# A change to a kernel

A Trainium2 kernel in Tile. Each change is traced through the code before it is run; then its result is given, and at the end why.

## The inputs

From the reference program:

~~~python
D_MODEL = 1024
BATCH = 1
SEQ = 1024
DEPTH = 1
CHUNK = 64
N_ATTN_HEADS = 8
HEAD_DIM = 64
ATTN_WIDTH = N_ATTN_HEADS * HEAD_DIM
CONV_GROUPS = 8
CONV_WIDTH_CH = 512
CONV_K = 3
Q_BLOCK = 128
FFN_HIDDEN = int(math.ceil(8 * D_MODEL / 3 / 256) * 256)
RMS_EPS = 1e-6
_COLS = [ATTN_WIDTH, ATTN_WIDTH, ATTN_WIDTH, N_ATTN_HEADS,
         CONV_WIDTH_CH, CONV_WIDTH_CH, CONV_WIDTH_CH,
         D_MODEL, D_MODEL]
IN_COLS = sum(_COLS)
_SPLITS = list(np.cumsum(_COLS)[:-1])
kernel_name = "hybrid_shortconv_fox_sandwich_block"
_drawn_inputs = setup_inputs
def setup_inputs(seed: int = 0) -> dict:
    key = jax.random.key(seed)
    ks = jax.random.split(key, 12)
    f32 = jnp.float32
    def nrm(k, shape, fan_in):
        return jax.random.normal(k, shape, f32) * (fan_in ** -0.5)
    def gain(k):
        return 1.0 + 0.05 * jax.random.normal(k, (DEPTH, D_MODEL), f32)
    return {
        "x": jax.random.normal(ks[0], (BATCH, SEQ, D_MODEL), f32),
        "norm_mix_pre": gain(ks[1]),
        "norm_mix_post": gain(ks[2]),
        "w_in": nrm(ks[3], (DEPTH, D_MODEL, IN_COLS), D_MODEL),
        "b_f": 2.0 + 0.5 * jax.random.normal(ks[4], (DEPTH, N_ATTN_HEADS), f32),
        "conv_w": nrm(ks[5], (DEPTH, CONV_K, CONV_WIDTH_CH), CONV_K),
        "w_branch": nrm(ks[6], (DEPTH, 2, ATTN_WIDTH, D_MODEL), ATTN_WIDTH),
        "w_out": nrm(ks[7], (DEPTH, D_MODEL, D_MODEL), D_MODEL),
        "norm_ffn_pre": gain(ks[8]),
        "norm_ffn_post": gain(ks[9]),
        "w_gate_up": nrm(ks[10], (DEPTH, D_MODEL, 2 * FFN_HIDDEN), D_MODEL),
        "w_down": nrm(ks[11], (DEPTH, FFN_HIDDEN, D_MODEL), FFN_HIDDEN),
    }
def setup_inputs(seed=0):
    import zlib
    import numpy as np
    out = dict(_drawn_inputs(seed))
    spreads = {}
    factors = {}
    for name, (base, spread) in spreads.items():
        noise = np.random.default_rng([zlib.crc32(name.encode()), seed]).standard_normal(out[name].shape)
        drawn = base * np.exp(spread * noise) if base else spread * noise
        out[name] = __import__('jax').numpy.asarray(drawn.astype(out[name].dtype))
    for name, factor in factors.items():
        out[name] = (out[name] * factor).astype(out[name].dtype)
    return out
~~~

## The kernel

This version passes the check below. Parts that the changes do not touch are left out, as marked.

~~~python
from collections import defaultdict, deque
from contextlib import ExitStack
from types import SimpleNamespace
import concourse.bass as bass
import concourse.tile as tile
from concourse import mybir
from concourse.masks import make_identity, make_upper_triangular
from concourse._compat import with_exitstack
F32 = mybir.dt.float32
F32R = mybir.dt.float32r
AF = mybir.ActivationFunctionType
ALU = mybir.AluOpType
PSUM = bass.MemoryType.PSUM
DRAM = bass.MemoryType.DRAM
P = 128
S = 1024
D = 1024
KT = D // P
ST = S // P
NC = 512
H = 8
# ... lines 22 to 27 left out
EPS = 1e-6
ROOT = 1.0 / 32
# ... lines 30 to 33 left out
VF = AW + H
# ... lines 35 to 38 left out
def block_kernel(
# ... lines 40 to 42 left out
    norm_mix_pre: bass.AP,
    norm_mix_post: bass.AP,
    w_in: bass.AP,
    b_f: bass.AP,
# ... lines 47 to 54 left out
):
    n1, n2 = slice(0, NC), slice(NC, S)
    engines = ("tensor", "vector", "scalar", "gpsimd", "sync")
    strict = [()]
    class InOrder:
        def __init__(self, name):
            self.name, self.engine = name, getattr(bass_nc, name)
        def __getattr__(self, name):
            def call(*args, **kw):
                ins = getattr(self.engine, name)(*args, **kw)
                if self.name in strict[0] and ins is not None:
# ... lines 66 to 78 left out
    def pool(name, bufs=1, side="left", space=None):
        kw = dict(name=name, bufs=bufs)
        if space is not DRAM:
            kw["reuse_waits"] = "tile"
        if space is not None:
            kw["space"] = space
        else:
            kw["side"] = side
        stack = ExitStack()
        ctx.callback(stack.close)
        return stack.enter_context(tc.tile_pool(**kw)), stack.close
    def f32(ap):
        return ap.bitcast(F32)
# ... lines 92 to 95 left out
    def mul(o, a, b):
        nc.vector.tensor_tensor(o, a, b, op=ALU.mult)
    def copy(o, a):
        nc.scalar.activation(o, a, AF.Copy)
    def split(hi, lo, src):
        copy(hi, src)
        sub(lo, src, f32(hi))
    def mm3(ps, a, b, start, stop, **kw):
        ah, al = a
        bh, bl = b
        nc.tensor.matmul(ps, ah, bh, start=start, stop=False, **kw)
        nc.tensor.matmul(ps, ah, bl, start=False, stop=False, **kw)
        nc.tensor.matmul(ps, al, bh, start=False, stop=stop, **kw)
    cpool, _ = pool("const")
    stat, _ = pool("stat", 4, side="right")
    dpool, _ = pool("dram", space=DRAM)
    c_dram = dpool.tile([H, S], F32, name="c_dram")
    v_dram = dpool.tile([S, AW], F32, name="v_dram")
    x2_dram = dpool.tile([S, D], F32, name="x2_dram")
    qk_dram = [dpool.tile([2, P, S], F32, name=f"qk_dram{j}") for j in range(4)]
    ya_dram = [dpool.tile([P, S], F32, name=f"ya_dram{m}") for m in range(4)]
    a_dram = {
        o: [dpool.tile([2, P, NC], F32, name=f"a_dram{o}{g}") for g in range(NG)]
        for o in ("A11", "A12", "A22", "S1", "S2", "S3", "S4")
    }
    pre_dram = [dpool.tile([2, P, NC], F32, name=f"pre_dram{f}") for f in range(NPRE)]
    ri_dram = [dpool.tile([2, S], F32, name=f"ri_dram{j}") for j in range(4)]
    wt_dram = [dpool.tile([2, 4, P, 2, NC], F32, name=f"wt_dram{n}") for n in range(2)]
    w22_dram = dpool.tile([2, 4, P, NC], F32, name="w22_dram")
    sg_dram = [dpool.tile([2, P, S], F32, name=f"sg_dram{d}") for d in range(8)]
    cw = cpool.tile([P, 3, 4], F32, name="cw")
    bf = cpool.tile([P, H], F32, name="bf")
    ff = cpool.tile([P, ST, H], F32, name="ff")
    gcol = cpool.tile([P, KT], F32, name="gcol")
    ident = cpool.tile([P, P], F32, name="ident")
    make_identity(bass_nc, ident)
# ... lines 132 to 144 stand in the diff
        return g
    def st_tile(name, w=1):
        return stat.tile([P, w], F32, tag=name, name=name)
    def rms_scale(ms, plus=EPS, tile_=st_tile, w=1, between=None):
        va = ms
        if plus is not None:
            va = tile_("va", w)
            nc.gpsimd.tensor_scalar(va, ms, plus, None, op0=ALU.add)
        r1 = tile_("r1", w)
        nc.gpsimd.tensor_tensor(r1, va, power[:, :w], op=ALU.pow)
        if between:
            between()
        return r1
    def with_eps(o, a, b):
        nc.vector.scalar_tensor_tensor(o, a, EPS, b, op0=ALU.add, op1=ALU.add)
    zp, z_close = pool("z", side="right")
    def z_tile(name, dt=F32, w=S):
        return zp.tile([P, S], dt, tag="z", name=name, bufs=2)[:, :w]
    h_pool, h_close = pool("h1", side="right")
    def h_pair(name, shape):
        return [h_pool.tile(shape, F32R, name=f"{name}{t}") for t in "hl"]
    hB11 = h_pair("hB11", [P, 4, NC])
    hT12 = h_pair("hT12", [P, 2, 4, NC])
    hB21 = h_pair("hB21", [P, 4, NC])
    hT34 = h_pair("hT34", [P, 2, 4, NC])
    hB22 = h_pair("hB22", [P, 4, NC])
    ax, ax_close = pool("ax", side="right")
# ... lines 172 to 182 stand in the diff
        return ap.tile([P, NC + P], F32, tag="b12", name="b12", bufs=2)
    def load_wv():
        k = len(wrs)
        if k < 4:
            wr = ax.tile([P, VF], F32, tag="wr", name="wr", bufs=4)
        else:
            wr = b12_tile()[:, :VF] if k < 6 else z_tile("wr", w=VF)
# ... lines 190 to 206 stand in the diff
        return av.tile([P, VF], F32, tag="vs", name="vs", bufs=2)
# ... lines 208 to 215 stand in the diff
        for _ in range(n):
            nc.tensor.matmul(
# ... lines 218 to 234 stand in the diff
        return xt, hn, ssq
# ... lines 236 to 264 stand in the diff
        def high(self, q):
# ... lines 266 to 274 stand in the diff
                hh, hl = (t[:, :, ss] for t in hb_)
                split(hh, hl, tps[q])
                ops.append((hh, hl))
            def rest():
                for q in range(2):
                    copy(hraw[:, 4 * q : 4 * q + 4, ss], tps[q])
            return ops, rest
        b12 = b12_tile()[:, :NC].rearrange("p (a b) -> p a b", b=P)
        b12h = ap.tile([P, 4, P], F32R, tag="b12h", name="b12h", bufs=2)
        b12l = ap.tile([P, 4, P], F32R, tag="b12l", name="b12l", bufs=2)
        split(b12h, b12l, tps[0])
        bot = [t[:, :, ss] for t in hB22]
        split(*bot, tps[1])
        copy(b12, tps[0])
        def rest():
            t12, t34 = (
                z_tile(n).rearrange("p (t k s) -> p t k s", t=2, k=4) for n in ("t12", "t34")
            )
            sub(t12[:, 0], b12, hraw[:, 0:4, ss])
            sub(t12[:, 1], tps[1], t12[:, 0])
            sub(t34[:, 0], tps[1], b12)
            sub(t34[:, 1], hraw[:, 4:8, ss], t12[:, 1])
            split(*(t[:, :, :, ss] for t in hT12), t12)
            split(*(t[:, :, :, ss] for t in hT34), t34)
        return [(b12h, b12l), bot], rest
    hv = VF // 2
    class Parts:
        def __init__(self, ops):
            self.ops, self.seen = ops, 0
            self.pv = psa.tile([P, 2, NC], F32, tag="pv", name="pv", bufs=2)
        def run(self, what, *ks):
            a, w = {"hh": (0, wvh), "lh": (1, wvh), "hl": (0, wvl)}[what]
            for k in ks:
                self.seen += 1
                for n in range(2):
                    nc.tensor.matmul(
                        self.pv[:, n, :hv], self.ops[k // 4][a][:, k % 4, :],
                        w[:, k, n * hv : (n + 1) * hv],
                        start=self.seen == 1, stop=self.seen == 3 * KT,
                    )
    def v_tile(st, ops):
        pv = psa.tile([P, 2, NC], F32, tag="pv", name="pv", bufs=2)
        for k in range(KT):
            src = ops[k // 4]
            for n in range(2):
                cs = slice(n * hv, (n + 1) * hv)
                mm3(
                    pv[:, n, :hv],
                    (src[0][:, k % 4, :], src[1][:, k % 4, :]),
                    (wvh[:, k, cs], wvl[:, k, cs]),
                    k == 0,
                    k == KT - 1,
# ... lines 327 to 444 stand in the diff
        if st + 1 < ST:
            cur = turn(st + 1, hn)
        if st + 2 < ST:
            hn = norm(st + 2)
        if st + 3 == ST:
            ax_close()
            w0, w0_close = pool("w0", side="right")
            def w0_tile(tag, dt=F32R):
                return w0.tile([P, KT, P], dt, tag=tag, name=tag, bufs=1)
            r0, h0, l0 = w0_tile("r0", F32), w0_tile("h0"), w0_tile("l0")
            nc.sync.dma_start(r0, win[:, C_Q : C_Q + P].rearrange("(k p) m -> p k m", p=P))
            split(h0, l0, r0)
        if st > 2:
            v_tile(st, ops)
            rest()
        else:
            v2 = Parts(ops)
            for q in range(2):
# ... lines 463 to 468 stand in the diff
    wpool, _ = pool("w")
    def flat(t):
        return t.rearrange("p a b -> p (a b)")
    def kblk(t):
        return t.rearrange("p (a b) -> p a b", b=P)
    def wtile(tag, bufs, dt=F32, shape=(P, KT, P)):
        return wpool.tile(list(shape), dt, tag=tag, name=tag, bufs=bufs)
    def raw_t():
        return wtile("raw", 3)
    def hi_t():
        return wtile("hi", 4, F32R)
    def lo_t():
        return wtile("lo", 3, F32R)
    def s4_t():
        return wtile("s4", 1, F32, (P, 4, P))
    def s4h_t():
        return wtile("s4h", 2, F32R, (P, 4, P))
    def s4l_t():
        return wtile("s4l", 2, F32R, (P, 4, P))
    def kmaj(src):
        return src.rearrange("(k p) m -> p k m", p=P)
    LO, UP = slice(0, 4), slice(4, 8)
    def prep_first(src1, there=None):
        if there is None:
# ... lines 493 to 495 left out
            split(h1, l1, r1)
        else:
            r1, h1, l1 = there
        return dict(A11=(h1[:, LO], l1[:, LO]), A12=(h1[:, UP], l1[:, UP])), r1
    def rest_steps(src2, r1):
# ... lines 501 to 505 left out
        s2, s3 = sx[:, LO], sx[:, UP]
# ... lines 507 to 509 left out
        sub(s2, s1, a11)
        s4 = s4_t()
        sub(s4, a12, s2)
        yield
        hx, lx = hi_t(), lo_t()
        split(hx, lx, sx)
        yield
        h2, l2 = hi_t(), lo_t()
        split(h2, l2, r2)
        yield
        h4, l4 = s4h_t(), s4l_t()
        split(h4, l4, s4)
        yield dict(
# ... lines 523 to 526 left out
    def prep_rest(src2, r1):
# ... lines 528 to 531 left out
        s2, s3 = sx[:, LO], sx[:, UP]
# ... lines 533 to 535 left out
        sub(s2, s1, a11)
        hx, lx = hi_t(), lo_t()
        split(hx, lx, sx)
        h2, l2 = hi_t(), lo_t()
        split(h2, l2, r2)
        s4 = s4_t()
        sub(s4, a12, s2)
        h4, l4 = s4h_t(), s4l_t()
        split(h4, l4, s4)
        return dict(
# ... lines 546 to 556 left out
    def bank(psp, name):
        return psp.tile([P, NC], F32, tag="mm", name=name)
    def prod(ps, w, b, first):
        (ah, al), (bh, bl) = w, b
        kw = {} if first else dict(skip_group_check=True)
        for k in range(4):
            mm3(
# ... lines 564 to 568 left out
                **kw,
# ... lines 570 to 572 left out
    def strassen_first(w, hb, psp, tmp):
# ... lines 574 to 576 left out
        copy(p1, b1)
        prod(b1, w["A12"], hb[B21], False)
        return b1, p1
    def strassen(w, hb, psp, tmp, p1=None, steps=None):
        def add_(*args):
            if steps is None:
# ... lines 583 to 588 left out
        if p1 is None:
# ... lines 590 to 592 left out
            copy(p1, b1)
# ... lines 594 to 600 left out
        if b1 is not None:
# ... lines 602 to 610 left out
    def wo_steps(k):
        both = []
        for tag, row in (("r0", k), ("l0", k + 4)):
            t = w0_tile(tag, F32)
            nc.sync.dma_start(flat(t), wout_d[row * P : (row + 1) * P, :])
            both.append(flat(t).rearrange("p (a b) -> p a b", a=2))
        yield
        a, b = both
# ... lines 619 to 629 left out
        for n, t in enumerate(both):
            yield
            h = flat(w0_tile("h0")).rearrange("p (a b) -> p a b", a=2)
            copy(h, t)
# ... lines 634 to 639 left out
    class Pairs:
        def __init__(self, srcs, prep=None):
            self.srcs = deque(srcs)
            self.q = deque()
            self.prep = prep or prep_pair
        def fill(self, n):
            while self.srcs and len(self.q) < n:
                self.q.append(self.prep(*self.srcs.popleft()))
        def get(self, n=2):
            self.fill(n)
            return self.q.popleft()
        def later(self):
            src1, src2 = self.srcs.popleft()
# ... lines 653 to 666 left out
    pad(t0_, 32, "pad_t")
# ... lines 668 to 680 left out
    def forget_sums():
# ... lines 682 to 686 left out
        nc.vector.scalar_tensor_tensor(na, ff, -1.0, ff, op0=ALU.mult, op1=ALU.min)
# ... lines 688 to 704 left out
        for st in range(1, ST):
            add(pre[:, st, :], pre[:, st - 1, :], logf[:, st - 1, :])
        return logf, pre
    def forget_store(logf, pre):
        cps = bank(psm, "cps")[:, : ST * H].rearrange("p (s h) -> p s h", s=ST)
        nc.tensor.matmul(cps, tri, logf, start=True, stop=False)
        nc.tensor.matmul(cps, ones, pre, start=False, stop=True)
        nc.vector.tensor_copy(cs_, cps.rearrange("p s h -> p h s"))
        ctp = bank(psm, "ctp")[:, :P]
        nc.tensor.transpose(ctp[: H * ST, :], cs_.rearrange("p h s -> p (h s)"), ident)
# ... lines 715 to 717 left out
    def cb_of(j, e, again=False):
        key = j, e, again
        if key not in cbs:
            if j % 2 and not again:
                cbs[key] = t1.tile([P, S], F32, tag="cb", name="cb", bufs=2)
            else:
                cbs[key] = rows4[:, e]
            nc.sync.dma_start(cbs[key], c_dram[2 * j + e].partition_broadcast(P))
        return cbs[key]
    cbs, qks, stacks, vs_, rsums = {}, {}, {}, {}, {}
    def k_load(j):
        kl = flat(lo_t()) if j % 2 else z_tile("kl", F32R)
        nc.sync.dma_start(f32(kl), qk_dram[j][1])
        qks[j] = [None, kl]
    def q_load(j):
        qks[j][0] = flat(raw_t()) if j else z_tile("q0")
# ... lines 734 to 736 left out
    def split_q(j, c):
        qq, (qh, ql, _, _) = qks[j][0], stacks[j]
        nc.scalar.activation(qh[:, c], qq[:, c], AF.Copy, scale=-0.125)
        return lambda: nc.vector.scalar_tensor_tensor(
            ql[:, c], qq[:, c], -0.125, f32(qh[:, c]), op0=ALU.mult, op1=ALU.subtract
        )
    def split_k(j, c):
        _, _, kh, kl = stacks[j]
        copy(kh[:, c], f32(kl[:, c]))
        if c.stop == S:
            return lambda: sub(kl, f32(kl), f32(kh))
    def load_v(j):
        if j:
            t = t1.tile([P, ST, P], F32, tag="v", name="v", bufs=2)
        else:
            t = z_tile("v0").rearrange("p (s c) -> p s c", c=P)
# ... lines 753 to 758 left out
    def qk_joined(j, i, s):
        qh, ql, kh, kl = stacks[j]
        sps_ = [pss.tile([P, 2, NC], F32, tag="S", name="sp", bufs=2) for _ in range(2)]
        both = [x.rearrange("p b k -> p (b k)") for x in sps_]
        w, n = (s + 1) * P, (i + 1) * P
        for x, o, k0, k1 in ((s, 0, 0, w), (i, w, 0, NC - w), (i, w, NC - w, n)):
            qi = slice(x * P, (x + 1) * P)
            for m, (q_, k_) in enumerate(((qh, kh), (qh, kl), (ql, kh))):
                for e in range(2):
                    r = slice(e * HD, (e + 1) * HD)
                    nc.tensor.matmul(
                        both[e][:, o + k0 : o + k1], q_[r, qi], k_[r, k0:k1],
                        start=(m == 0), stop=(m == 2),
                    )
        return [x[:, w : w + n] for x in both], [x[:, :w] for x in both]
    def qk(j, i):
# ... lines 775 to 778 left out
        parts = [(0, n // 2), (n // 2, n)] if wide else [(0, n)]
        qi = slice(i * P, (i + 1) * P)
        for b, (k0, k1) in enumerate(parts):
            for x, (q_, k_) in enumerate(((qh, kh), (qh, kl), (ql, kh))):
                for e in range(2):
                    r = slice(e * HD, (e + 1) * HD)
# ... lines 785 to 802 left out
    def mask_of(t, i):
        j = steps[t][0]
        if j < 3 and i < 2:
            for e in range(2):
# ... lines 807 to 809 left out
                b = slice(i * P, (i + 1) * P)
# ... lines 811 to 815 left out
    def p_tile(t, e):
        if (t, e) not in ps_:
            if t == 1:
                ps_[t, e] = flat(wtile("sx", 1) if e else raw_t())
            else:
                ps_[t, e] = (
                    t1.tile([P, S], F32, tag="p", name="pt", bufs=2) if t % 2 else rows4[:, 2 + e]
# ... lines 823 to 827 left out
    def row_max(t, i, e):
# ... lines 829 to 832 left out
        pt, nm = p_cols(t, i, e), st_tile("nm")
# ... lines 834 to 837 left out
        nc.vector.tensor_tensor_reduce(
            *args, 1.0, 3e38, op0=ALU.add, op1=ALU.min, accum_out=nm
        )
        nms[t, i, e] = nm
    def expo(t, i, e):
        c = e * ST + i
        pt = p_cols(t, i, e)
        nc.scalar.activation(
            pt, pt, AF.Exp, bias=nms.pop((t, i, e)), scale=-1.0,
            accum_out=rsums[steps[t][0]][:, c : c + 1],
        )
    def turn_bank(t, e, half, engine):
# ... lines 850 to 853 left out
        if (t, e) not in ptTs:
            ptTs[t, e] = (
                t1.tile([P, ST, P], F32, tag="pT", name="ptT", bufs=4)
# ... lines 857 to 859 left out
        if (t, e, half) == (NU - 1, 1, 0):
            tps = kblk(pst.tile([P, NC], F32, tag="mb", name="tps"))
        else:
            tps = pss.tile([P, 4, P], F32, tag="T", name="tps", bufs=2)
        for k in ks:
            nc.tensor.transpose(
                tps[:, k - ks[0], :], ps_[t, e][:, k * P : (k + 1) * P], ident
            )
        o, a = ptTs[t, e][:, ks[0] : ks[-1] + 1, :], tps[:, : len(ks), :]
        def drain():
            if engine == "ACT":
                copy(o, a)
# ... lines 872 to 887 left out
    def last_pair(w):
# ... lines 889 to 892 left out
        all_ = slice(0, S)
        mask_of(0, 7)
        nc.scalar.activation(warm, ones[:, 0:1], AF.Exp)
        pr(ma, "A11", B11, True)
        copy(c21, ma)
# ... lines 898 to 936 left out
    h1b = [hB11, hB21, hB22]
    for hh, hl in (hT12, hT34):
        h1b += [(hh[:, b], hl[:, b]) for b in range(2)]
    for ij, (kind, j, _, _) in enumerate(jobs):
# ... lines 941 to 944 left out
        if ij < 2:
            if ij == 0:
# ... lines 947 to 952 left out
                firsts = []
                for n, (w, _) in enumerate(heads):
# ... lines 955 to 959 left out
                    copy(p1, b1)
# ... lines 961 to 963 left out
                    firsts.append((c11, p1, b2))
                next(rest0)
                rest0 = next(rest0)
                for c11, p1, b2 in firsts:
# ... lines 968 to 970 left out
            (w, r1), (c11, p1, _) = heads[ij], firsts[ij]
            w = {**w, **(prep_rest(wcols(jobs[ij][3]), r1) if ij else rest0)}
            if ij == 1:
                pairs.q.append(pairs.prep(*pairs.srcs.popleft()))
# ... lines 975 to 993 left out
        if kind == "qk":
            so = c11
            if ij > 1:
                so = pp.tile([P, NC], F32, tag="so", name="so")
                copy(so, c11)
            for r, c, t in ((0, n1, so), (0, n2, c12), (1, n1, c21), (1, n2, c22)):
                nc.gpsimd.dma_start(qk_dram[j][r, :, c], t)
        elif kind == "z":
            zt = z_tile("zt")
            mul(zt[:, n1], c21, c11)
            mul(zt[:, n2], c12, c22)
            zts[j] = zt
        elif kind == "gb":
            for m, parts in ((j, (c11, c12)), (j + 1, (c21, c22))):
                zt = zts.pop(m)
                for n in range(2):
                    o = n * NC
                    ot = pp.tile([P, NC], F32, tag="so", name="ot")
                    nc.scalar.activation(
                        ot, zt[:, o : o + NC], AF.Copy, scale=cw[:, 2, m : m + 1]
                    )
                    for t in (1, 0):
                        lag = 2 - t
                        c = slice(0 if n else lag, NC)
                        nc.vector.scalar_tensor_tensor(
                            ot[:, c], zt[:, o + c.start - lag : o + NC - lag],
                            cw[:, t, m : m + 1], ot[:, c], op0=ALU.mult, op1=ALU.add,
                        )
                    mul(ot, ot, parts[n])
                    nc.gpsimd.dma_start(ya_dram[m][:, o : o + NC], ot)
        else:
# ... lines 1025 to 1031 left out
            for r, c, t in ((0, n1, so), (0, n2, c12), (1, n1, c21), (1, n2, c22)):
# ... lines 1033 to 1037 left out
    um = um_pool.tile([P, KT, S], F32, name="um")
# ... lines 1039 to 1042 left out
    def halves_of(n, name="y"):
        return [
            yq.tile([P, 4, NC], F32R, tag=f"y{t}{n}", name=f"{name}{t}{n}", bufs=1) for t in "hl"
# ... lines 1046 to 1049 left out
    t1, t1_close = pool("att1")
    for _ in range(2):
        t1.tile([P, S], F32, tag="p", name="pt", bufs=2)
    strict[0] = engines
    yas = {}
    def load_ya(n, m):
# ... lines 1056 to 1058 left out
        for x in range(2):
            nc.sync.dma_start(yr[:, x], ya_dram[m + x][:, (n1, n2)[n]])
            yas[n, m + x] = yr[:, x]
    def halve(hi, lo, src):
        copy(hi, src)
        return lambda: sub(lo, src, f32(hi))
    def split_ya(n, m):
        yh, yl = ya2[n]
        return halve(yh[:, m, :], yl[:, m, :], yas.pop((n, m)))
# ... lines 1068 to 1073 left out
    def load_sg(d):
        for n, ns in enumerate((n1, n2)):
            sgs[d, n] = sg_tile()
            nc.sync.dma_start(sgs[d, n], sg_dram[d][0][:, ns])
    def split_wa(d):
        wh, wl = s4h_t(), s4l_t()
        r, was[d] = was[d], (wh, wl)
        return halve(wh, wl, r)
    def branch_a(d, n, psp, tag):
        ns = (n1, n2)[n]
# ... lines 1084 to 1087 left out
        wh, wl = was[d]
        for k in range(4):
            mm3(
                ps, (wh[:, k, :], wl[:, k, :]), (ya2[n][0][:, k, :], ya2[n][1][:, k, :]),
# ... lines 1092 to 1102 left out
    def inverse(j, part=None):
        n = ST if part is None else ST // 2
        o = (part or 0) * n
        invs[j] = st_tile("ri", 2 * ST)[:, : 2 * n].rearrange("p (e i) -> p e i", e=2)
# ... lines 1107 to 1109 left out
    def inverse_rows(j, psp, tag, bufs=1, part=None):
        n = ST if part is None else ST // 2
        o = slice((part or 0) * n * P, ((part or 0) + 1) * n * P)
        tr = psp.tile([P, 4, P], F32, tag=tag, name="tr", bufs=bufs)[: 2 * n, 0, :]
        nc.tensor.transpose(tr, invs[j].rearrange("p e i -> p (e i)"), ident)
        def drain():
            rT = t1.tile([2 * ST, P], F32, tag="rT", name="rT", bufs=2)[: 2 * n]
# ... lines 1117 to 1121 left out
            rb = tp_.tile([P, S], F32, tag="rb", name="rb", bufs=1)[:, : n * P]
            for e in range(2):
                nc.sync.dma_start(
                    rb[e * HD : (e + 1) * HD, :], ri_dram[j][e, o].partition_broadcast(HD)
                )
            if part is None:
                rbs[j, 0], rbs[j, 1] = rb[:, n1], rb[:, n2]
            else:
                rbs[j, part] = rb
        return drain
    po = [None]
    def pv_pair(t):
# ... lines 1134 to 1137 left out
        for i in rows_:
# ... lines 1139 to 1151 left out
            if i in end:
                parts = [(i, 0, 4)]
                if j < 3:
                    parts = [(1, 0, 4)] if i else [(5, 0, 3), (0, 3, 1)]
                for i0, a0, m in parts:
                    o = yb[:, j, i0 * P : (i0 + m) * P].rearrange("p (a b) -> p a b", a=m)
                    copies.append((o, po[0][:, a0 : a0 + m, :]))
        return lambda: [copy(*c) for c in copies]
    def divide(j, n):
        ns = (n1, n2)[n]
# ... lines 1162 to 1176 left out
    def split_wb(k):
        wbh.append(flat(hi_t()))
        wbl.append(z_tile("wbl", F32R) if k == 1 else flat(lo_t()))
# ... lines 1180 to 1183 left out
    for j, parts in (
        (1, ((2, "k", n1), (2, "k", n2), (3, "q", n2), (5, "q", n1))),
        (2, ((7, "k", n1), (8, "k", n2), (8, "q", n2), (10, "q", n1))),
        (3, ((12, "k", n1), (13, "q", n1), (13, "k", n2), (15, "q", n2))),
    ):
        cuts[parts[0][0]].append(do(qk_tiles, j))
        for t, what, c in parts:
# ... lines 1191 to 1195 left out
    for d, t in enumerate((5, 7, 10, 12, 14, 17, 20, 22)):
        cuts[t].append(do(split_wa, d))
    for k, t in enumerate((17, 19, 21, 22)):
# ... lines 1199 to 1203 left out
    for d, t in enumerate((2, 5, 7, 10, 12, 14, 17, 20)):
        at[t].append(do(load_wa, d))
    for d, t in enumerate((3, 5, 9, 11, 13, 15, 18, 21)):
# ... lines 1207 to 1211 left out
    for t, (j, part) in rows.items():
        at[t - 1].append(do(inverse, j, part))
        for n in range(2) if part is None else ():
# ... lines 1215 to 1219 left out
    for t in range(2, NU + 2):
        turned = None
# ... lines 1222 to 1226 left out
        if t == NU:
            early = [m for m in (next(fill) for _ in range(units.pop(t))) if m]
        if 5 < t <= NU:
            po_copy = pv_pair(t - 2)
        if t in rows:
            turned = inverse_rows(rows[t][0], pst, "mb", part=rows[t][1])
# ... lines 1233 to 1242 left out
        if turned:
            turned()
# ... lines 1245 to 1254 left out
        lows = [f for f in (g() for g in cuts.pop(t, ())) if f]
        muls = [m for m in (next(fill, None) for _ in range(units.get(t, 0))) if m]
        if t > NU:
            drain = inverse_rows(3, pss, "T", 2, 1)
            while lows:
                lows.pop(0)()
# ... lines 1261 to 1278 left out
        for f in lows + muls + at.pop(t, []):
            f()
    assert not at and not cuts and next(fill, None) is None, (at, cuts)
# ... lines 1282 to 1287 left out
    def yb_split(n, ks):
        ns = (n1, n2)[n]
        for k in ks:
            split(yb2[n][0][:, k, :], yb2[n][1][:, k, :], yb[:, k, ns])
    for m in branch_a(KT - 1, 0, psm, "mm"):
        pass
    for n in range(2):
        nc.scalar.activation(sgs[KT - 1, n], sgs[KT - 1, n], AF.Sigmoid)
    m()
    yb2 = [halves_of(0)]
    for m in branch_a(KT - 2, 1, psm, "mm"):
# ... lines 1299 to 1301 left out
    for m in branch_a(KT - 1, 1, psm, "mm"):
# ... lines 1303 to 1311 left out
    def wide_op(p, name, n=1):
        shape = [P, 4, NC] if n == 1 else [P, n, 4, NC]
        return [p.tile(shape, F32R, tag=f"{name}{t}", name=f"{name}{t}", bufs=1) for t in "hl"]
    def load_sum(op, n, x):
        for t, o in enumerate(op):
# ... lines 1317 to 1322 left out
    for t, o in enumerate(w22):
        nc.gpsimd.dma_start(f32(o), w22_dram[t].rearrange("k p c -> p k c"))
    def load_wo(row, c):
        wr = raw_t().rearrange("p a b -> p (a b)").rearrange("p (a b) -> p a b", a=2)
        nc.sync.dma_start(
            wr, wout_d[row * P : (row + 2) * P, c].rearrange("(k p) c -> p k c", p=P)
        )
        return wr
    def um_of(p):
        s0, s1 = (slice((2 * p + t) * P, (2 * p + t + 1) * P) for t in range(2))
        return um[:, :, s0], um[:, :, s1]
    def halves(hi, lo, src):
        copy(hi, src)
        return lambda: sub(lo, src, f32(hi))
    def um_first(p, tiles):
        h1, l1 = tiles()
        return (
            dict(A11=(h1[:, LO], l1[:, LO]), A12=(h1[:, UP], l1[:, UP])),
# ... lines 1341 to 1349 left out
    def um_x(sx, tiles):
        hx, lx = tiles()
        return dict(S2=(hx[:, LO], lx[:, LO]), S3=(hx[:, UP], lx[:, UP])), halves(hx, lx, sx)
    def um_2(p):
        h2, l2 = hi_t(), lo_t()
        return (
            dict(S1=(h2[:, LO], l2[:, LO]), A22=(h2[:, UP], l2[:, UP])),
            halves(h2, l2, um_of(p)[1]),
        )
    def um_4(p, sx):
# ... lines 1360 to 1362 left out
        return dict(S4=(h4, l4)), halves(h4, l4, s4)
# ... lines 1364 to 1366 left out
    def um_ops0():
        w, low = um_first(0, from_raw)
        low()
        ops0.update(w)
        sx = um_sums(0)
        w, low = um_x(sx, lambda: (raw_t().bitcast(F32R), lo_t()))
# ... lines 1373 to 1377 left out
        return low, low2, low4
    for n in range(2):
        ns = slice(n * NC, (n + 1) * NC)
        for d in range(KT):
            ds_ = slice(d * P, (d + 1) * P)
            sg = sg_tile()
            nc.sync.dma_start(sg, sg_dram[d][1, :, ns])
            if d == KT - 1:
# ... lines 1386 to 1388 left out
            ps = psm.tile([P, NC], F32, tag="mm", name="pbb")
# ... lines 1390 to 1397 left out
            if n == 0 and d < 4:
                op, half = (w11, w21)[d // 2], slice(d % 2 * 2, d % 2 * 2 + 2)
                split(
                    op[0][:, half], op[1][:, half],
                    load_wo(d * 2, n1),
# ... lines 1403 to 1413 left out
    for t, (o, q) in enumerate(zip(w4, (nc.sync, nc.gpsimd))):
# ... lines 1415 to 1421 left out
    for low in lows:
        low()
    class Rows:
        def __init__(self, p):
            self.p = p
            self.s2 = es_tile("s2", 4)
            self.c, self.hn = {}, {}
        def square(self, t, n, c):
            nc.scalar.activation(
                um_of(self.p)[0][:, LO], kblk(c), AF.Square, scale=ROOT,
                accum_out=self.s2[:, 2 * n + t : 2 * n + t + 1],
            )
            self.c[t, n] = c
        def scale(self, between=None):
            ssq = es_tile("ssq")
            with_eps(ssq, self.s2[:, 0:2], self.s2[:, 2:4])
            self.rs = rms_scale(ssq, None, es_tile, 2, between)
        def load_g(self):
            self.gpo = flat(raw_t() if self.p < 3 else wtile("sx", 1))
            nc.sync.dma_start(self.gpo, norm_mix_post[0].partition_broadcast(P))
# ... lines 1442 to 1444 left out
        def load_x(self, tiles):
            self.x = tiles
            for t, x in enumerate(tiles):
                nc.sync.dma_start(x, kblk(x2d[self.rows(t), :]))
        def rows(self, t):
            return slice((2 * self.p + t) * P, (2 * self.p + t + 1) * P)
        def residual(self, *ts):
            if 0 in ts:
                self.x2 = [z_tile("x2") for _ in range(2)]
            for t in ts:
                for n, ns in enumerate((n1, n2)):
                    nc.vector.scalar_tensor_tensor(
                        self.x2[t][:, ns], self.c[t, n], self.rs[:, t : t + 1],
                        self.gpo[:, ns], op0=ALU.mult, op1=ALU.mult,
                    )
                    if self.x[t] is None:
# ... lines 1461 to 1463 left out
                if self.x[t] is not None:
                    add(kblk(self.x2[t]), kblk(self.x2[t]), self.x[t])
        def squares(self, *ts):
            if not self.hn:
                self.ssq = es_tile("ssq")
            for t in ts:
                nc.gpsimd.dma_start(x2_dram[self.rows(t), :], self.x2[t])
                self.hn[t] = flat(raw_t())
                nc.scalar.activation(
                    self.hn[t], self.x2[t], AF.Square, scale=ROOT,
                    accum_out=self.ssq[:, t : t + 1],
                )
        def normed(self, between=None):
            rs = self.rs = rms_scale(self.ssq, EPS, es_tile, 2, between)
            return lambda: [
                nc.scalar.activation(self.hn[t], self.x2[t], AF.Copy, scale=rs[:, t : t + 1])
                for t in range(2)
            ]
        def turn(self):
            both = slice(2 * self.p * P, (2 * self.p + 2) * P)
            for q in range(4):
                tp = psm.tile([P, 2, 2 * P], F32, tag="mm", name="tp")
                for k in range(2):
                    for t in range(2):
                        nc.tensor.transpose(
                            tp[:, k, t * P : (t + 1) * P],
                            self.hn[t][:, (2 * q + k) * P : (2 * q + k + 1) * P], ident,
                        )
                for k in range(2):
                    kt = 2 * q + k
                    nc.scalar.activation(
                        um[:, kt, both], tp[:, k, :], AF.Copy, scale=gcol[:, kt : kt + 1]
                    )
# ... lines 1497 to 1499 left out
    def f_load(f):
        if f in (5, 6):
            fw[f] = [(s4h_t if f == 5 else s4l_t)() for _ in range(2)]
            for n, t in enumerate(fw[f]):
# ... lines 1504 to 1509 left out
    def f_halves(f):
        r = fw[f]
        h, l = hi_t(), lo_t()
        if f in (5, 6):
            lows = [halves(h[:, c], l[:, c], f32(x)) for c, x in zip((LO, UP), r)]
            low = lambda: [x() for x in lows]
        else:
            low = halves(h, l, r)
        fw[f] = dict(A11=(h[:, LO], l[:, LO]), A12=(h[:, UP], l[:, UP]))
        return low
    def f_a(f):
# ... lines 1521 to 1523 left out
        copy(p1, b1)
        nc.gpsimd.dma_start(pre_dram[f][0], p1)
        fw[f]["b1"] = b1
    def f_b(f):
        w = fw.pop(f)
        prod(w["b1"], w["A12"], hb[B21], False)
        c11 = t_(fp, "c12" if f + 1 < NPRE else "c22")
        copy(c11, w["b1"])
# ... lines 1532 to 1535 left out
    def hb_split(n):
        op = wide_op(wo_pool, ("w11", "w21")[n])
        hb.append(op)
        lows = [
            halves(*(t[:, k : k + 2] for t in op), um[:, 4 * n + k : 4 * n + k + 2, n1])
            for k in (0, 2)
        ]
        def low():
            for x in lows:
                x()
        return low
    w = ops0
    prev = None
    for p in range(4):
# ... lines 1550 to 1554 left out
        copy(p1, b1)
# ... lines 1556 to 1582 left out
        if not more:
            here.load_x([
                wo_pool.tile([P, 2 * KT, 2 * P], F32, tag=f"w12{t}", name="xt", bufs=1)[:, :KT, :P]
# ... lines 1586 to 1646 left out
        for low in lows:
            low()
        yield
        for low in late:
# ... lines 1651 to 1729 left out
    def y_sums(k):
        y1, y2 = y_slot(2 * k), y_slot(2 * k + 1)
        u = um[:, 4 * (k % 2) + 2 : 4 * (k % 2) + 4, :].rearrange("p a (b c) -> p (a b) c", b=2)
        ops = dict(A11=y1[:, n1], A12=y2[:, n1], A22=y2[:, n2])
# ... lines 1734 to 1742 left out
    for f in range(NF):
# ... lines 1744 to 1768 left out
        if f == NF - 2:
            ra, rb = pairs_of(raw_t()), pairs_of(raw_t())
# ... lines 1771 to 1790 left out
    def g_tile(tag, bufs, dt=F32):
# ... lines 1792 to 1837 left out
    def prep_down(a, b, g):
# ... lines 1839 to 1842 left out
        rb, then = moving(b, g)
# ... lines 1844 to 1862 left out
    def down(acc, ops, k, sl, start, stop, first):
        (ah, al), (bh, bl) = ops
        ss = slice(sl * P, (sl + 1) * P)
        kw = {} if first else dict(skip_group_check=True)
# ... lines 1867 to 1870 left out
    def product(acc, first, done, tail=1, between=None):
        for g in range(NG - tail):
            ops = get_down()
# ... lines 1874 to 1895 left out
    def square(c, key, sl):
        junk = gp.tile([P, NC], F32, tag="junk", name="junk", bufs=2)
        nc.scalar.activation(junk, c, AF.Square, scale=ROOT, accum_out=sums[key][:, sl : sl + 1])
# ... lines 1899 to 1901 left out
    def load_x2(tile_):
        xt = gp.tile([P, D], F32, tag="x2", name="x2t", bufs=4)
# ... lines 1904 to 1909 left out
    rs0, xts0 = [], []
# ... lines 1911 to 1915 left out
            with_eps(sums["both"], sums["c11"], sums["c12"])
# ... lines 1917 to 1924 left out
    def last(sl):
        square(xb[sl], "c21", sl)
        one = slice(sl, sl + 1)
        rs = rms_scale(
            sums["c21"][:, one], sums["rest"][:, one],
            between=lambda: mul(p1[sl], xb[sl], gfo[:, n1]),
# ... lines 1931 to 1940 left out
    product(
        zb, False, to(c12, copy, zb),
        between=lambda sl: sq_scale(c11[sl], c11[sl], "c11", sl),
    )
    product(xb, False, to(c12, add, c12, xb))
    product(xb, False, to(c22, add, c22, xb), between=rows_0)
# ... lines 1947 to 1981 left out
~~~

## The check

Each version is built for the chip and then run in the instruction-level simulator with its race detector on. The run must end, and the outputs must be finite and agree with the reference within bounds. A version can fail by a data race, a semaphore race, a deadlock, NaN or inf, wrong values, a read of memory that it has not written, or a refusal by the build. The simulator fills memory that was never written with NaN and refuses most reads of bytes that still belong to an earlier tile. Tile gives a tile its slot at its first write; tiles of one tag take their slots in the order in which the code first writes them, while other ready work may be reordered; a deadlock over slots is found when the kernel is built. The race detector takes semaphore waits and drains, with what follows from them, as order. Queue order serves between TensorE's matmuls and transposes, except in the row-tile case below; on another engine it does not order a compute instruction's write after an earlier compute instruction's read, whatever the distance. It also counts as data races, when nothing orders them, two engines on one PSUM bank and 32-partition quadrant, reads included; two matmuls from different row tiles of one tiling mode into one bank and quadrant; and two Pool instructions in which different Q7 cores both read or both write the same 16 partitions, the cores being counted from each operand's start partition. A wait on an engine's compute instruction covers its earlier compute instructions. Most reads of SBUF or PSUM bytes last written under another tensor's name are refused, padding included.

## Change 1, to the kernel above

~~~diff
--- before.py
+++ after.py
@@ -132,13 +132,12 @@
     tri = cpool.tile([P, P], F32, name="tri")
     make_upper_triangular(bass_nc, tri)
     ones = cpool.tile([P, P], F32, name="ones")
-    nc.vector.memset(ones, 1.0)
     mask = cpool.tile([P, P], F32, name="mask")
     def pad(p, columns, name):
         p.tile([P, columns], F32, name=name, bufs=1)
     power = stat.tile([P, 8], F32, name="power", bufs=1)
     nc.gpsimd.memset(power, -0.5)
-    pad(stat, 112, "pad_s")
+    pad(stat, 144, "pad_s")
     def bcast_row(row, p, **kw):
         g = p.tile([P, row.shape[-1]], F32, **kw)
         nc.sync.dma_start(g, row.partition_broadcast(P))
@@ -172,11 +171,13 @@
     ap, ap_close = pool("a")
     av, av_close = pool("av")
     psa, psa_close = pool("psa", 4, space=PSUM)
-    def load_x(st):
+    def load_x(st, between=None):
         xt = ax.tile([P, D], F32, tag="x", name="xt", bufs=3)
         rows = x2d[st * P : (st + 1) * P, :]
-        for c in (n1, n2) if st == 0 else (slice(0, D),):
+        for c in (n1, n2) if between else (slice(0, D),):
             nc.sync.dma_start(xt[:, c], rows[:, c])
+            if between and c is n1:
+                between()
         return xt
     wrs = []
     def b12_tile():
@@ -190,17 +191,19 @@
         nc.sync.dma_start(wr, win[k * P : (k + 1) * P, C_V : C_V + VF])
         wrs.append(wr)
     strict[0] = engines
+    zero = ap.tile([P, 4, P], F32R, tag="b12h", name="zero", bufs=2)
+    nc.vector.memset(f32(zero), 0.0)
+    nc.vector.memset(ones, 1.0)
     gm = ax.tile([P, D], F32, name="gm")
     g8 = gm[:KT, :P]
-    xq = deque([load_x(0)])
-    nc.sync.dma_start(g8, norm_mix_pre[0].rearrange("(k p) -> k p", p=P))
-    xq.append(load_x(1))
-    for k in range(8):
+    nc.scalar.dma_start(g8, norm_mix_pre[0].rearrange("(k p) -> k p", p=P))
+    nc.gpsimd.dma_start(bf, b_f[0].partition_broadcast(P))
+    xts = [load_x(0, load_wv), load_x(1)]
+    for k in range(7):
         load_wv()
-        if k == 4:
-            xq.append(load_x(2))
+    xq = {2: load_x(2)}
     warm = st_tile("warm")
-    nc.scalar.activation(warm, ones[:, 0:1], AF.Square)
+    nc.scalar.activation(warm, f32(zero)[:, 0, 0:1], AF.Square)
     wvh = av.tile([P, KT, VF], F32R, name="wvh")
     wvl = av.tile([P, KT, VF], F32R, name="wvl")
     def vs_tile():
@@ -208,8 +211,6 @@
     for _ in range(2):
         vs_tile()
     spin = psa.tile([P, 2, NC], F32, tag="pv", name="spin", bufs=2)
-    zero = ap.tile([P, 4, P], F32R, tag="b12h", name="zero", bufs=2)
-    nc.vector.memset(f32(zero), 0.0)
     sub(mask, tri, ident)
     nc.vector.tensor_scalar(mask, mask, BIG, None, op0=ALU.mult)
     def spins(n):
@@ -218,17 +219,14 @@
                 spin[:, 0, :], zero[:, 0, :], zero.rearrange("p a b -> p (a b)"),
                 start=True, stop=True,
             )
-    spins(7)
+    spins(4)
     gps = psa.tile([P, 4, P], F32, tag="mm", name="gps")[:, 0, :KT]
-    nc.tensor.transpose(gps, g8, ident[:KT, :KT])
-    nc.sync.dma_start(gm, norm_mix_pre[0].partition_broadcast(P))
-    spins(3)
     def wv_high(k):
         copy(wvh[:, k, :], wrs[k])
     def wv_low(k):
         sub(wvl[:, k, :], wrs[k], f32(wvh[:, k, :]))
     def norm_sum(st):
-        xt = xq.popleft()
+        xt = xq.pop(st)
         hn = ap.tile([P, D], F32, tag="hn", name="hn", bufs=2)
         ssq = st_tile("ssq")
         nc.scalar.activation(hn, xt, AF.Square, scale=ROOT, accum_out=ssq)
@@ -236,29 +234,29 @@
     def norm_rest(st, xt, hn, rs):
         nc.vector.scalar_tensor_tensor(hn, xt, rs, gm, op0=ALU.mult, op1=ALU.mult)
         if st + 3 < ST:
-            xq.append(load_x(st + 3))
+            xq[st + 3] = load_x(st + 3)
         return hn
     def norm(st):
         xt, hn, ssq = norm_sum(st)
         return norm_rest(st, xt, hn, rms_scale(ssq))
-    def turned(hn):
-        tps = []
-        for q in range(2):
-            tp = psa.tile([P, 4, P], F32, tag="mm", name="tp")
-            for k in range(4):
-                kt = 4 * q + k
-                nc.tensor.transpose(tp[:, k, :], hn[:, kt * P : (kt + 1) * P], ident)
-            tps.append(tp)
-        return tps
+    def flat_(t):
+        return t.rearrange("p a b -> p (a b)")
+    def turned(hn, q):
+        tp = psa.tile([P, 4, P], F32, tag="mm", name="tp")
+        for k in range(4):
+            kt = 4 * q + k
+            nc.tensor.transpose(tp[:, k, :], hn[:, kt * P : (kt + 1) * P], ident)
+        return tp
     hraw = av.tile([P, KT, NC], F32, name="hraw")
-    class Scaled:
+    class First:
         def __init__(self, st):
             self.ss = slice(st * P, (st + 1) * P)
             self.ops = [tuple(t[:, :, self.ss] for t in b) for b in (hB11, hB21)]
+            self.tps, self.xt = {}, xts[st]
         def raw(self, q):
             return hraw[:, 4 * q : 4 * q + 4, self.ss]
-        def turn(self, hn):
-            self.tps = turned(hn)
+        def turn(self, q):
+            self.tps[q] = turned(self.xt, q)
         def scale(self, q):
             g = gcol[:, 4 * q : 4 * q + 4].unsqueeze(2).broadcast_to([P, 4, P])
             mul(self.raw(q), self.tps[q], g)
@@ -266,9 +264,16 @@
             copy(self.ops[q][0], self.raw(q))
         def low(self, q):
             sub(self.ops[q][1], self.raw(q), f32(self.ops[q][0]))
+        def square(self):
+            self.ssq = st_tile("ssq")
+            nc.scalar.activation(
+                self.xt, self.xt, AF.Square, scale=ROOT, accum_out=self.ssq
+            )
+        def root(self):
+            self.rs = rms_scale(self.ssq)
     def turn(st, hn):
         ss = slice(st % 4 * P, (st % 4 + 1) * P)
-        tps = turned(hn)
+        tps = [turned(hn, q) for q in range(2)]
         if st < 4:
             ops = []
             for q, hb_ in enumerate((hB11, hB21)):
@@ -327,118 +332,85 @@
                 )
         v_out(st, pv)
     flast = []
-    def v_out(st, pv):
+    def v_out(st, pv, **kw):
         vs = vs_tile()
-        copy(vs.rearrange("p (n c) -> p n c", n=2), pv[:, :, :hv])
+        nc.scalar.activation(
+            vs.rearrange("p (n c) -> p n c", n=2), pv[:, :, :hv], AF.Copy, **kw
+        )
         nc.gpsimd.dma_start(v_dram[st * P : (st + 1) * P, :], vs[:, :AW])
         flast.append((st, vs))
         if st:
             for t, x in flast:
                 add(ff[:, t, :], x[:, AW:VF], bf)
             flast.clear()
-    xt = xq.popleft()
-    hn = ap.tile([P, D], F32, tag="hn", name="hn", bufs=2)
-    s2, part = st_tile("s2", 2), st_tile("nm")
-    for n, c in enumerate((n1, n2)):
-        nc.scalar.activation(
-            hn[:, c], xt[:, c], AF.Square, scale=ROOT, accum_out=s2[:, n : n + 1]
-        )
-        if n == 0:
-            nc.vector.tensor_scalar(part, s2[:, 0:1], EPS, None, op0=ALU.add)
-    rs0 = rms_scale(s2[:, 1:2], part)
-    nc.vector.tensor_scalar(hn[:, n1], xt[:, n1], rs0, None, op0=ALU.mult)
-    nc.scalar.activation(hn[:, n2], xt[:, n2], AF.Identity, scale=rs0)
+    firsts = [First(t) for t in range(2)]
+    later, norms = {}, {}
+    def square(t):
+        if t < 2:
+            firsts[t].square()
+        else:
+            later[t] = norm_sum(t)
+        if t == 0:
+            nc.sync.dma_start(gm, norm_mix_pre[0].partition_broadcast(P))
+            xq[3] = load_x(3)
+        if t == 1:
+            xq[4] = load_x(4)
+    def root(t):
+        if t < 2:
+            firsts[t].root()
+        else:
+            norms[t] = rms_scale(later[t][2])
+    def step(o):
+        n = int(o[-1])
+        if o[:2] in ("wh", "wl", "sq", "pw"):
+            return dict(wh=wv_high, wl=wv_low, sq=square, pw=root)[o[:2]](n)
+        if o[0] == "x":
+            return firsts[int(o[1])].turn(n)
+        if o[0] == "p":
+            return parts[int(o[3])].run(o[1:3], n)
+        getattr(firsts[int(o[1])], dict(s="scale", h="high", l="low")[o[0]])(n)
+    def steps_(row):
+        for o in row.split():
+            step(o)
+    firsts[0].turn(0)
+    nc.tensor.transpose(gps, g8, ident[:KT, :KT])
+    spins(1)
     nc.vector.tensor_copy(gcol, gps)
-    xq.append(load_x(3))
-    t0, t1 = Scaled(0), Scaled(1)
-    t0.turn(hn)
-    spins(4)
-    xt1, hn1, ssq1 = norm_sum(1)
-    wv_high(0)
-    t0.scale(0)
-    t0.high(0)
-    def between():
-        t0.scale(1)
-        t0.low(0)
-    rs1 = rms_scale(ssq1, between=between)
-    v0, v1 = Parts(t0.ops), Parts(t1.ops)
-    v0.run("hh", 0)
-    spins(1)
-    wv_high(1)
-    v0.run("hh", 1)
-    v0.run("lh", 0, 1)
-    t0.high(1)
-    nc.vector.tensor_scalar(hn1[:, n1], xt1[:, n1], rs1, None, op0=ALU.mult)
-    nc.scalar.activation(hn1[:, n2], xt1[:, n2], AF.Identity, scale=rs1)
-    xq.append(load_x(4))
-    spins(1)
-    t1.turn(hn1)
-    wv_low(0)
-    wv_high(2)
-    v0.run("hh", 2)
-    v0.run("lh", 2)
-    v0.run("hl", 0)
-    wv_high(3)
-    t0.low(1)
-    v0.run("hh", 3)
-    v0.run("lh", 3)
-    wv_high(4)
-    t1.scale(0)
-    t1.high(0)
-    wv_low(1)
-    v0.run("hh", 4)
-    v0.run("lh", 4)
-    v0.run("hl", 1)
-    wv_high(5)
-    t1.low(0)
-    t1.scale(1)
-    v1.run("hh", *range(4))
-    v1.run("lh", *range(4))
-    wv_high(6)
-    wv_low(2)
-    t1.high(1)
-    v1.run("hl", 0, 1)
-    t1.low(1)
-    wv_high(7)
-    wv_low(3)
-    for k in (2,):
-        v0.run("hl", k)
-        v1.run("hl", k)
-    v0.run("hh", 5)
-    v0.run("lh", 5)
-    xt2, hn, ssq2 = norm_sum(2)
-    v0.run("hl", 3)
-    v1.run("hl", 3)
-    wv_low(4)
-    v0.run("hh", 6)
-    v0.run("lh", 6)
-    sum3 = norm_sum(3)
-    def between():
-        for k in (5, 6, 7):
-            wv_low(k)
-    rs2 = rms_scale(ssq2, between=between)
-    v1.run("hh", 4, 5)
-    v1.run("lh", 4, 5)
-    v0.run("hl", 4)
-    v1.run("hl", 4)
-    norm_rest(2, xt2, hn, rs2)
-    v0.run("hh", 7)
-    v0.run("lh", 7)
-    v1.run("hh", 6)
-    v1.run("lh", 6)
-    v0.run("hl", 5, 6, 7)
-    rs3 = rms_scale(sum3[2])
-    v_out(0, v0.pv)
-    v1.run("hh", 7)
-    v1.run("lh", 7)
-    v1.run("hl", 5, 6)
-    cur = turn(2, hn)
-    v1.run("hl", 7)
+    parts = [Parts(f.ops) for f in firsts]
+    steps_(
+        "s00 wh0 h00 x01 wl0 phh00 s01 phl00 l00 h01 x10 plh00 s10 wh1 x11 l01 h10 "
+        "phh01 plh01 wl1 wh2 phh10 phl10 phh11 wh3 l10 phl01 phl11 s11 phh02 plh02 phh12 "
+        "wl2 h11 plh10 plh11 wl3 plh12 wh4 phh03 plh03 wh5 l11 phh13 plh13 sq0 phl02 wl4 "
+        "phl12 phh04 wl5 plh04 phl03 wh6 pw0 phl13 phh14 sq2 phh05 wl6 plh05 phh15 plh14 "
+        "plh15 wh7 pw2 phl04 phl14 phh06 plh06 sq3 sq1"
+    )
+    hn = norm_rest(2, *later[2][:2], norms[2])
+    steps_("phh16 plh16 phl05 phl15 phh07 pw3 wl7 pw1")
+    later[2] = turn(2, hn)
+    hn = norm_rest(3, *later[3][:2], norms[3])
+    steps_("plh07 phl06 phl07")
+    v_out(0, parts[0].pv, scale=firsts[0].rs)
+    steps_("phh17 plh17 phl16 phl17")
+    v_out(1, parts[1].pv, scale=firsts[1].rs)
+    cur = later[2]
     strict[0] = ("vector", "scalar", "gpsimd")
-    nc.gpsimd.dma_start(bf, b_f[0].partition_broadcast(P))
-    hn = norm_rest(3, *sum3[:2], rs3)
-    v_out(1, v1.pv)
     cur[1]()
+    def settle():
+        z = z_tile("rs")
+        dg = z[:, : 2 * P].rearrange("p (t c) -> p t c", t=2)
+        rb = z[:, 2 * P : 4 * P]
+        for t, f in enumerate(firsts):
+            nc.gpsimd.tensor_scalar(dg[:, t, :], ident, f.rs, None, op0=ALU.mult)
+        rp = psa.tile([P, 4, P], F32, tag="mm", name="rp")[:, :2, :]
+        nc.tensor.matmul(flat_(rp), ones, flat_(dg), start=True, stop=True)
+        copy(rb, flat_(rp))
+        both = slice(0, 2 * P)
+        for q, (hh, hl) in enumerate((hB11, hB21)):
+            raw = hraw[:, 4 * q : 4 * q + 4, both]
+            nc.gpsimd.tensor_tensor(
+                raw, raw, rb.unsqueeze(1).broadcast_to([P, 4, 2 * P]), op=ALU.mult
+            )
+            split(hh[:, :, both], hl[:, :, both], raw)
     strict[0] = ()
     for st in range(2, ST):
         ops, rest = cur
@@ -463,6 +435,7 @@
                 for what in ("hh", "hl", "lh"):
                     v2.run(what, *range(4 * q, 4 * q + 4))
             v_out(2, v2.pv)
+            settle()
     av_close()
     ap_close()
     psa_close()
~~~

### Trace

1. The hunks in order.
 - (a) The `ones` memset moves; `pad_s` goes from 112 to 144 columns (+128 B).
 - (b) `load_x` gains a callback between its two halves.
 - (c) `zero` and `ones` are memset after `strict[0] = engines`. The `g8` load moves to the scalar queue and the `bf` load moves up. The x/wr load order changes, and `xq` becomes a dict.
 - (d) Spins drop to 4, then 1. `norm_sum` pops by key, and `turned` works per half.
 - (e) `Scaled` becomes `First`, which transposes raw x and squares it in place.
 - (f) `v_out` takes a scale. The hand schedule becomes strings run by `step`.
 - (g) `settle` is added: a `z` slot, an `mm` bank, rewrites of `hraw`, `hB11`, `hB21`.

2. (a) Is `ones` read before its new memset? The old early reader was `warm`, which now reads `f32(zero)[:, 0, 0:1]`, and that is memset a few lines above. The next printed reader is `settle`. For space, the `s2` tag leaves `stat` (`st_tile("s2", 2)` is gone). Four slots at 32 B each come to 128 B, which the pad's 32 extra columns match. The `nm` tag survives through `row_max`.

3. (b, c) `load_x(0, load_wv)` writes half n1, then wr0, then half n2; `load_x(1)` follows, then 7 more calls of `load_wv`. That makes 8: four `wr`, two `b12`, two `z`, as before. `zero` is still the first writer in tag `b12h`.
 The `x` tag has 3 slots: x0, x1, x2, then x3 in `square(0)`. x3 needs x0 released, and x0's last access is the Square traced just before it. x4 is loaded in `square(1)`, after x1's last access. x5 follows `norm_rest(2)`, x6 follows `norm_rest(3)`. The keys popped (2, 3, 4, …) are all set earlier.

4. Could strict order on the sync queue make a cycle? The order is x0, wr, x1, wr…, x2, gm, x3, x4, x5, x6. The gm load overwrites `g8`, so it waits on the `gps` transpose, which needs x0, `g8`, `ident` and, through the spins ahead of it, `zero`. x3 waits on sq0, and sq3 reads x3. On ACT the order is sq0, sq2, sq3, sq1, so sq3 does not need x4, which waits on sq1. `norm_rest(2)` needs gm and x2, both issued earlier. No wait points backwards.

5. (f) `step` parsing: "phh00" gives `parts[0].run("hh", 0)`; "pw0" is caught by the first test; "x01" is `firsts[0].turn(1)`; "s00", "h00", "l00" reach the `getattr`; "sq0" is caught before "s".
 Counting group 0: hh 0–6 in the first string, 7 in the second; lh 0–6, then 7 in the third; hl 0–4, 5, then 6 and 7. That is 24. Group 1: hh 0–5, 6, 7; lh 0–5, 6, 7; hl 0–4, 5, 6, 7. Again 24. `stop=self.seen == 3 * KT` therefore falls on the last matmul, "plh07 phl06 phl07" and "phh17 … phl17".

6. Is any operand used before it is traced?
 - First trips: phh00 follows wh0 and h00; phl00 follows wl0; plh00 follows l00.
 - Middle: phh04 needs wh4 and h01, both earlier; plh04 needs l01; plh13 needs l10; phh14 needs h11; plh14 needs l11; phl03 needs wl3.
 - Last: phh07 needs wh7, phl07 needs wl7 (second string), phl06 needs wl6.
 - sq0 follows x00 and x01, and sq1 follows x10 and x11, so the in-place Square destroys x only after the transposes. The write after PE's read is tracked on the same tile. `pw2` and `pw3` precede both `norm_rest` calls.

7. PSUM: `pv` has 2 slots of two banks, `mm` 4 of one, 8 banks. The `mm` order is x00, gps, x01, x10, x11, then turn(2) twice. x11 needs a slot, and the gcol copy already drains gps. turn(2) reuses banks drained by s00 and s01. `spin` and group 0 take the `pv` slots; group 1 takes spin's after the last `spins(1)`. Group 2 needs group 0 drained by `v_out(0)`, which precedes it. Each pair of banks gets its own start matmul.

8. Values: for tiles 0 and 1 the V operand is x times gain, without the row factor. The PSUM row is the sequence position, so `scale=firsts[0].rs` (a [P, 1] operand) on the drain restores it. The ACTIVATE in the Trainium skill's ScalarE page is func(scale·in + bias), with scale allowed per partition. `ff` takes its columns from the scaled `vs`, then adds `bf`, loaded long before. Correct.

9. (g) `dg[:, t, :]` is ident times rs_t; ones.T @ dg puts rs_t[c] on every partition; `rb` is [P, 256]. `raw` is [P, 4, 256], with columns 0–255 belonging to tiles 0 and 1. Multiplying gives the normalised h, and `split` rewrites both halves of `hB11` and `hB21`. The later reader `rest` for st=4 takes `hraw` columns 0–127 and is traced at st=4, after `settle` at st=2. Pool touches only SBUF here (`ident`, `rs`, `dg`, `hraw`, `rb`), all operands starting at partition 0, so each core keeps its own 16 partitions; PSUM is read by ACT's `copy`. The matmul writes 256 fp32 columns, within one bank.

10. Does `rs` survive until `settle`? The `r1` tag has 4 slots, used in order rs0, rs2, rs3, rs1. `norm(4)` in the st=2 trip asks for a fifth, traced before `settle` reads rs0 and rs1. If the fifth must take rs0's slot, its pow waits for `dg`. Does `dg` wait on that pow? `dg` needs ident, rs0, rs1 and a `z` slot. The `z` slots are freed by wl6 and wl7. `strict[0] = ()` is set before the loop, so no order edge pins `dg` behind the pow, and ready work may pass it. rs2's slot is also free once `norm_rest(2)` has run. No cycle on either reading.

11. `rp` in `mm`: turn(3) holds two banks until `rest()` at st=3, turn(2)'s are drained by `cur[1]()`, and `rp` takes a third. turn(4) needs two, one free and one from `rp` after `copy(rb, …)`, which depends on nothing in turn(4). The two `hn` slots go to tiles 2 and 3; tile 4 reuses one after turn(2).

12. `z` bytes: `dg` fills columns 0–255 and `rb` 256–511, each read exactly where written under the tile "rs". In `gm`, `g8` is fully loaded on 8 partitions before its transpose, and all of `gm` is loaded before `norm_rest`. Nothing unwritten is read.

13. Rebindings: `parts`, `square`, `firsts` are reused later in the body, but every `step` and `settle` call comes earlier.

14. No fault was found. The riskiest new access is `settle`'s late read of rs0 and rs1 across the four-slot `r1` tag. A pass is forecast, with slot scheduling the remaining doubt.

Verdict before the run: it passes the check (chance of passing: 80 in 100).

### Result

The version passed the check. It also gave the right result on a Trainium2 chip.

## Why change 1 passed

A near version read memory that it had not written, or went out of bounds:

~~~text
RuntimeError: Attempt to read data for sbuf tensor bf_142 (id: 7) accessed memory that's uninitialized
~~~

From that version to this one:

~~~diff
--- before.py
+++ after.py
@@ -138,5 +138,5 @@
     power = stat.tile([P, 8], F32, name="power", bufs=1)
     nc.gpsimd.memset(power, -0.5)
-    pad(stat, 112, "pad_s")
+    pad(stat, 144, "pad_s")
     def bcast_row(row, p, **kw):
         g = p.tile([P, row.shape[-1]], F32, **kw)
@@ -198,8 +198,9 @@
     g8 = gm[:KT, :P]
     nc.scalar.dma_start(g8, norm_mix_pre[0].rearrange("(k p) -> k p", p=P))
+    nc.gpsimd.dma_start(bf, b_f[0].partition_broadcast(P))
     xts = [load_x(0, load_wv), load_x(1)]
     for k in range(7):
         load_wv()
-    xq = deque([load_x(2)])
+    xq = {2: load_x(2)}
     warm = st_tile("warm")
     nc.scalar.activation(warm, f32(zero)[:, 0, 0:1], AF.Square)
@@ -226,5 +227,5 @@
         sub(wvl[:, k, :], wrs[k], f32(wvh[:, k, :]))
     def norm_sum(st):
-        xt = xq.popleft()
+        xt = xq.pop(st)
         hn = ap.tile([P, D], F32, tag="hn", name="hn", bufs=2)
         ssq = st_tile("ssq")
@@ -234,5 +235,5 @@
         nc.vector.scalar_tensor_tensor(hn, xt, rs, gm, op0=ALU.mult, op1=ALU.mult)
         if st + 3 < ST:
-            xq.append(load_x(st + 3))
+            xq[st + 3] = load_x(st + 3)
         return hn
     def norm(st):
@@ -352,7 +353,7 @@
         if t == 0:
             nc.sync.dma_start(gm, norm_mix_pre[0].partition_broadcast(P))
-            xq.append(load_x(3))
+            xq[3] = load_x(3)
         if t == 1:
-            xq.append(load_x(4))
+            xq[4] = load_x(4)
     def root(t):
         if t < 2:
@@ -382,8 +383,8 @@
         "wl2 h11 plh10 plh11 wl3 plh12 wh4 phh03 plh03 wh5 l11 phh13 plh13 sq0 phl02 wl4 "
         "phl12 phh04 wl5 plh04 phl03 wh6 pw0 phl13 phh14 sq2 phh05 wl6 plh05 phh15 plh14 "
-        "plh15 wh7 pw2 phl04 phl14 phh06 plh06 sq3"
+        "plh15 wh7 pw2 phl04 phl14 phh06 plh06 sq3 sq1"
     )
     hn = norm_rest(2, *later[2][:2], norms[2])
-    steps_("phh16 plh16 phl05 phl15 phh07 sq1 pw3 wl7 pw1")
+    steps_("phh16 plh16 phl05 phl15 phh07 pw3 wl7 pw1")
     later[2] = turn(2, hn)
     hn = norm_rest(3, *later[3][:2], norms[3])
@@ -394,5 +395,4 @@
     cur = later[2]
     strict[0] = ("vector", "scalar", "gpsimd")
-    nc.gpsimd.dma_start(bf, b_f[0].partition_broadcast(P))
     cur[1]()
     def settle():
~~~

The easiest place to break was the first read of `bf`. `v_out(1, parts[1].pv, scale=firsts[1].rs)` is the first call with a true `st`, so it runs `add(ff[:, t, :], x[:, AW:VF], bf)` for tiles 0 and 1. In the kernel before the change, `nc.gpsimd.dma_start(bf, b_f[0].partition_broadcast(P))` stood just ahead of `v_out(1, v1.pv)`. The rewrite moves `v_out(1, ...)` ahead of `cur = later[2]`.

The near version still issued the `bf` load after `cur = later[2]`, so the load was traced after its reader. Tile derives dependencies from the traced order: a read traced before any write has no producer to wait for, and the later write only waits for the read. The message names `bf_142` as uninitialized, which fits exactly this read.

This version issues the load right after the `g8` load, before `load_x(0, load_wv)`, so the `add` gets a wait on it. The dict `xq`, the earlier `sq1` and the wider `pad_s` also differ, but none of them touches `bf`. The rule comes from the code's order, Tile's tracking and the message.

The trace in hindsight. The forecast was right. Step 8 decided it with "then adds `bf`, loaded long before"; step 1 had noted the move. The near run shows this was the live risk, though step 14 ranked the `r1` slots above it.

Step 6 is false in "`pw2` and `pw3` precede both `norm_rest` calls": `pw3` is in the second string, after `norm_rest(2, ...)` and before `norm_rest(3, ...)`. Only `pw2` precedes both. The order is still sound, since tile 2 uses `norms[2]` alone.

Step 7's "Each pair of banks gets its own start matmul" is loose: `run` issues one matmul per bank at each `k`, so each bank of the pair has its own start.

Recounted and holding: 24 steps per group (48 matmuls, 24 into each bank), 8 PSUM banks, 128 B of pad against 4 × 32 B, `r1` order rs0, rs2, rs3, rs1.

The pass settles the slot doubts of steps 10 and 11 for this build; step 10's account of how the scheduler gets there remains a guess.

To carry over. When a reschedule moves a consumer call earlier, find each constant tile that it reads, including under a condition such as `if st:`, and check that its load is still issued before that call in code order; Tile makes no wait for a write traced after the read.
